# Query/key normalization in the second block: gain folded into the ScalarE PSUM drain, final multiply moved from VectorE to GpSimd

A Trainium2 kernel in raw Bass, reviewed for correctness before it was run.

## The reference

~~~python
import jax, jax.numpy as jnp
from jax import lax
import numpy as np
import math
D_MODEL = 1024
BATCH = 1
SEQ = 256
DEPTH = 1
CHUNK = 64
EPS = 1e-6
N_BRANCH = 2
CONV_DIM = D_MODEL
CONV_WIDTH = 3
SSM_EXPAND = 2
D_SSM = SSM_EXPAND * D_MODEL
SSM_HEAD_DIM = 64
SSM_HEADS = D_SSM // SSM_HEAD_DIM
SSM_GROUPS = 8
SSM_STATE = 128
SSM_CONV_WIDTH = 4
SSM_CONV_DIM = D_SSM + 2 * SSM_GROUPS * SSM_STATE
DT_MIN = 1e-3
DT_MAX = 1e-1
D_FF = 4 * D_MODEL
N_MOD = 6
def proj_sizes():
    return (N_BRANCH * D_MODEL,
            CONV_DIM, CONV_DIM, CONV_DIM,
            D_SSM,
            SSM_CONV_DIM,
            SSM_HEADS)
def rms_norm(x, w):
    xf = x.astype(jnp.float32)
    y = xf * lax.rsqrt(jnp.mean(xf * xf, axis=-1, keepdims=True) + EPS)
    return (y * w.astype(jnp.float32)).astype(x.dtype)
def causal_depthwise_conv(x, w):
    k = w.shape[0]
    return lax.conv_general_dilated(
        x, w[:, None, :].astype(x.dtype), window_strides=(1,), padding=((k - 1, 0),),
        dimension_numbers=('NWC', 'WIO', 'NWC'), feature_group_count=x.shape[-1])
def ssd_scan(x, a, b, c):
    bsz, seqlen, h, p = x.shape
    g, n = b.shape[-2:]
    r = h // g
    nc = seqlen // CHUNK
    def to_chunks(t):
        return jnp.moveaxis(t.reshape(bsz, nc, CHUNK, *t.shape[2:]), 1, 0)
    xs = (to_chunks(x.reshape(bsz, seqlen, g, r, p)),
          to_chunks(a.reshape(bsz, seqlen, g, r)),
          to_chunks(b), to_chunks(c))
    tril = jnp.tril(jnp.ones((CHUNK, CHUNK), dtype=bool))[None, :, :, None, None]
    def step(state, inp):
        xq, aq, bq, cq = inp
        a_cum = jnp.cumsum(aq, axis=1)
        seg = a_cum[:, :, None] - a_cum[:, None, :]
        decay = jnp.exp(jnp.where(tril, seg, -jnp.inf))
        scores = jnp.einsum('btgn,bsgn->btsg', cq, bq)
        y_diag = jnp.einsum('btsg,btsgr,bsgrp->btgrp', scores, decay, xq)
        y_off = jnp.einsum('btgn,bgrpn->btgrp', cq, state) * jnp.exp(a_cum)[..., None]
        to_end = jnp.exp(a_cum[:, -1:] - a_cum)
        new_state = (state * jnp.exp(a_cum[:, -1])[..., None, None]
                     + jnp.einsum('bsgn,bsgr,bsgrp->bgrpn', bq, to_end, xq))
        return new_state, y_diag + y_off
    state0 = jnp.zeros((bsz, g, r, p, n), jnp.float32)
    _, y = lax.scan(step, state0, xs)
    return jnp.moveaxis(y, 0, 1).reshape(bsz, seqlen, h, p)
def mixer_sublayer(u, w_in, conv_w, ssm_conv_w, ssm_conv_b, dt_bias, a_log, d_skip,
                   ssm_norm_w, w_conv_out, w_ssm_out, w_o):
    bsz, seqlen, _ = u.shape
    proj = u @ w_in
    split_at = [int(v) for v in np.cumsum(proj_sizes())[:-1]]
    gl, cb, cc, cx, z, xbc, dt = jnp.split(proj, split_at, axis=-1)
    y_conv = cb * causal_depthwise_conv(cc * cx, conv_w)
    p_conv = y_conv @ w_conv_out
    xbc = jax.nn.silu(causal_depthwise_conv(xbc, ssm_conv_w) + ssm_conv_b.astype(xbc.dtype))
    xbc = xbc.astype(jnp.float32)
    xs, bs, cs = jnp.split(xbc, [D_SSM, D_SSM + SSM_GROUPS * SSM_STATE], axis=-1)
    xs = xs.reshape(bsz, seqlen, SSM_HEADS, SSM_HEAD_DIM)
    bs = bs.reshape(bsz, seqlen, SSM_GROUPS, SSM_STATE)
    cs = cs.reshape(bsz, seqlen, SSM_GROUPS, SSM_STATE)
    dt = jax.nn.softplus(dt.astype(jnp.float32) + dt_bias.astype(jnp.float32))
    a = -jnp.exp(a_log.astype(jnp.float32))
    y = ssd_scan(xs * dt[..., None], dt * a, bs, cs)
    y = y + d_skip.astype(jnp.float32)[:, None] * xs
    y = y.reshape(bsz, seqlen, D_SSM) * jax.nn.silu(z.astype(jnp.float32))
    yg = y.reshape(bsz, seqlen, SSM_GROUPS, D_SSM // SSM_GROUPS)
    yg = yg * lax.rsqrt(jnp.mean(yg * yg, axis=-1, keepdims=True) + EPS)
    y = (yg.reshape(bsz, seqlen, D_SSM) * ssm_norm_w.astype(jnp.float32)).astype(u.dtype)
    p_ssm = y @ w_ssm_out
    g_conv, g_ssm = jnp.split(jax.nn.sigmoid(gl), 2, axis=-1)
    merged = g_conv * p_conv + g_ssm * p_ssm
    return merged @ w_o
def first_inputs(seed: int = 0) -> dict:
    key = jax.random.key(seed)
    ks = jax.random.split(key, 24)
    d_proj = sum(proj_sizes())
    f32 = jnp.float32
    def nrm(k, shape, scale):
        return jax.random.normal(k, shape, f32) * scale
    dt0 = jnp.exp(jax.random.uniform(ks[10], (DEPTH, SSM_HEADS), f32,
                                     np.log(DT_MIN), np.log(DT_MAX)))
    dt_bias = dt0 + jnp.log(-jnp.expm1(-dt0))
    return {
        "x": nrm(ks[0], (BATCH, SEQ, D_MODEL), 1.0),
        "c": nrm(ks[1], (BATCH, D_MODEL), 1.0),
        "w_ada": nrm(ks[2], (DEPTH, D_MODEL, N_MOD * D_MODEL), 0.5 * D_MODEL ** -0.5),
        "b_ada": nrm(ks[3], (DEPTH, N_MOD * D_MODEL), 0.02),
        "ln1": 1.0 + nrm(ks[4], (DEPTH, D_MODEL), 0.1),
        "ln2": 1.0 + nrm(ks[5], (DEPTH, D_MODEL), 0.1),
        "w_in": nrm(ks[6], (DEPTH, D_MODEL, d_proj), D_MODEL ** -0.5),
        "conv_w": nrm(ks[7], (DEPTH, CONV_WIDTH, CONV_DIM), CONV_WIDTH ** -0.5),
        "ssm_conv_w": nrm(ks[8], (DEPTH, SSM_CONV_WIDTH, SSM_CONV_DIM), SSM_CONV_WIDTH ** -0.5),
        "ssm_conv_b": nrm(ks[9], (DEPTH, SSM_CONV_DIM), 0.01),
        "dt_bias": dt_bias,
        "a_log": jnp.log(jax.random.uniform(ks[11], (DEPTH, SSM_HEADS), f32, 1.0, 16.0)),
        "d_skip": 1.0 + nrm(ks[12], (DEPTH, SSM_HEADS), 0.1),
        "ssm_norm_w": 1.0 + nrm(ks[13], (DEPTH, D_SSM), 0.1),
        "w_conv_out": nrm(ks[14], (DEPTH, CONV_DIM, D_MODEL), CONV_DIM ** -0.5),
        "w_ssm_out": nrm(ks[15], (DEPTH, D_SSM, D_MODEL), D_SSM ** -0.5),
        "w_o": nrm(ks[16], (DEPTH, D_MODEL, D_MODEL), D_MODEL ** -0.5),
        "w_up": nrm(ks[17], (DEPTH, D_MODEL, D_FF), D_MODEL ** -0.5),
        "w_down": nrm(ks[18], (DEPTH, D_FF, D_MODEL), D_FF ** -0.5),
        "final_norm": 1.0 + nrm(ks[19], (D_MODEL,), 0.1),
    }
def first_block(x, c, w_ada, b_ada, ln1, ln2, w_in, conv_w, ssm_conv_w, ssm_conv_b,
              dt_bias, a_log, d_skip, ssm_norm_w, w_conv_out, w_ssm_out, w_o,
              w_up, w_down, final_norm):
    bsz = x.shape[0]
    c_act = jax.nn.silu(c)
    for i in range(DEPTH):
        mod = (c_act @ w_ada[i] + b_ada[i]).reshape(bsz, N_MOD, D_MODEL)[:, :, None, :]
        shift1, scale1, gate1 = mod[:, 0], mod[:, 1], mod[:, 2]
        shift2, scale2, gate2 = mod[:, 3], mod[:, 4], mod[:, 5]
        u = rms_norm(x, ln1[i]) * (1.0 + scale1) + shift1
        mix = mixer_sublayer(u, w_in[i], conv_w[i], ssm_conv_w[i], ssm_conv_b[i], dt_bias[i],
                             a_log[i], d_skip[i], ssm_norm_w[i], w_conv_out[i],
                             w_ssm_out[i], w_o[i])
        x = x + gate1 * mix
        u2 = rms_norm(x, ln2[i]) * (1.0 + scale2) + shift2
        hid = jnp.square(jax.nn.relu(u2 @ w_up[i]))
        x = x + gate2 * (hid @ w_down[i])
    return rms_norm(x, final_norm)
HEAD_DIM = 64
FOX_HEADS = 8
DIFF_HEADS = 4
FOX_WIDTH = FOX_HEADS * HEAD_DIM
DIFF_WIDTH = DIFF_HEADS * 2 * HEAD_DIM
MIX_WIDTH = FOX_WIDTH + DIFF_WIDTH
IN_WIDTH = 3 * FOX_WIDTH + FOX_HEADS + 3 * DIFF_WIDTH
D_FF_2 = ((8 * D_MODEL // 3 + 255) // 256) * 256
BLOCK_Q = 128
def _rms(x, g):
    xf = x.astype(jnp.float32)
    y = xf * lax.rsqrt(jnp.mean(xf * xf, axis=-1, keepdims=True) + EPS)
    return (y * g.astype(jnp.float32)).astype(x.dtype)
def _to_blocks(t):
    b, h, s = t.shape[:3]
    nb = s // BLOCK_Q
    t = t.reshape((b, h, nb, BLOCK_Q) + t.shape[3:])
    return jnp.moveaxis(t, 2, 0)
def _from_blocks(t):
    nb, b, h, bq, d = t.shape
    return jnp.moveaxis(t, 0, 2).reshape(b, h, nb * bq, d)
def _fox_attention(q, k, v, log_f):
    s_len = q.shape[2]
    scale = 1.0 / math.sqrt(q.shape[-1])
    cum = jnp.cumsum(log_f, axis=-1)
    key_pos = jnp.arange(s_len)
    starts = jnp.arange(s_len // BLOCK_Q) * BLOCK_Q
    def one_block(args):
        qi, ci, st = args
        s = jnp.einsum('bhqd,bhkd->bhqk', qi, k, preferred_element_type=jnp.float32) * scale
        s = s + ci[..., :, None] - cum[..., None, :]
        qpos = st + jnp.arange(BLOCK_Q)
        mask = key_pos[None, :] <= qpos[:, None]
        p = jax.nn.softmax(jnp.where(mask, s, -jnp.inf), axis=-1)
        return jnp.einsum('bhqk,bhkd->bhqd', p.astype(v.dtype), v)
    out = lax.map(one_block, (_to_blocks(q), _to_blocks(cum), starts))
    return _from_blocks(out)
def _diff_attention(q1, q2, k1, k2, v, lam, slopes):
    s_len = q1.shape[2]
    scale = 1.0 / math.sqrt(q1.shape[-1])
    key_pos = jnp.arange(s_len)
    starts = jnp.arange(s_len // BLOCK_Q) * BLOCK_Q
    def one_block(args):
        q1i, q2i, st = args
        qpos = st + jnp.arange(BLOCK_Q)
        dist = (qpos[:, None] - key_pos[None, :]).astype(jnp.float32)
        alibi = -slopes[:, None, None] * dist
        mask = dist >= 0
        s1 = jnp.einsum('bhqd,bhkd->bhqk', q1i, k1, preferred_element_type=jnp.float32) * scale + alibi
        s2 = jnp.einsum('bhqd,bhkd->bhqk', q2i, k2, preferred_element_type=jnp.float32) * scale + alibi
        p = (jax.nn.softmax(jnp.where(mask, s1, -jnp.inf), axis=-1)
             - lam * jax.nn.softmax(jnp.where(mask, s2, -jnp.inf), axis=-1))
        return jnp.einsum('bhqk,bhkd->bhqd', p.astype(v.dtype), v)
    out = lax.map(one_block, (_to_blocks(q1), _to_blocks(q2), starts))
    return _from_blocks(out)
def _modulate(x, g, shift, scale):
    return _rms(x, g) * (1.0 + scale[:, None, :]) + shift[:, None, :]
def second_inputs(seed: int = 0) -> dict:
    key = jax.random.key(seed)
    ks = jax.random.split(key, 20)
    f32 = jnp.float32
    nrm = lambda k, shape, s: jax.random.normal(k, shape, f32) * s
    d = D_MODEL
    return {
        "x": nrm(ks[0], (BATCH, SEQ, d), 1.0),
        "c": nrm(ks[1], (BATCH, d), 1.0),
        "ln1_g": 1.0 + nrm(ks[2], (DEPTH, d), 0.02),
        "ln2_g": 1.0 + nrm(ks[3], (DEPTH, d), 0.02),
        "w_ada": nrm(ks[4], (DEPTH, d, 6 * d), 0.5 * d ** -0.5),
        "b_ada": nrm(ks[5], (DEPTH, 6 * d), 0.02),
        "w_in": nrm(ks[6], (DEPTH, d, IN_WIDTH), d ** -0.5),
        "b_f": 1.5 + nrm(ks[7], (DEPTH, FOX_HEADS), 0.1),
        "fox_qk_g": 1.0 + nrm(ks[8], (DEPTH, 2, HEAD_DIM), 0.02),
        "diff_qk_g": 1.0 + nrm(ks[9], (DEPTH, 2, HEAD_DIM), 0.02),
        "diff_lam": nrm(ks[10], (DEPTH, 4, HEAD_DIM), 0.1),
        "diff_norm_g": 1.0 + nrm(ks[11], (DEPTH, 2 * HEAD_DIM), 0.02),
        "w_out": nrm(ks[12], (DEPTH, MIX_WIDTH, d), MIX_WIDTH ** -0.5),
        "w_gate": nrm(ks[13], (DEPTH, d, D_FF_2), d ** -0.5),
        "w_up": nrm(ks[14], (DEPTH, d, D_FF_2), d ** -0.5),
        "w_down": nrm(ks[15], (DEPTH, D_FF_2, d), D_FF_2 ** -0.5),
    }
def second_block(x, c, ln1_g, ln2_g, w_ada, b_ada, w_in, b_f, fox_qk_g, diff_qk_g,
              diff_lam, diff_norm_g, w_out, w_gate, w_up, w_down):
    b, s, d = x.shape
    cond = jax.nn.silu(c)
    slopes = 2.0 ** (-8.0 * jnp.arange(1, DIFF_HEADS + 1, dtype=jnp.float32) / DIFF_HEADS)
    splits = np.cumsum([FOX_WIDTH, FOX_WIDTH, FOX_WIDTH, FOX_HEADS,
                        DIFF_WIDTH, DIFF_WIDTH]).tolist()
    for l in range(DEPTH):
        mod = cond @ w_ada[l] + b_ada[l]
        sh1, sc1, g1, sh2, sc2, g2 = jnp.split(mod, 6, axis=-1)
        h = _modulate(x, ln1_g[l], sh1, sc1)
        u = h @ w_in[l]
        fq, fk, fv, fg, dq, dk, dv = jnp.split(u, splits, axis=-1)
        heads = lambda t, n, hd: t.reshape(b, s, n, hd).transpose(0, 2, 1, 3)
        fq = _rms(heads(fq, FOX_HEADS, HEAD_DIM), fox_qk_g[l, 0])
        fk = _rms(heads(fk, FOX_HEADS, HEAD_DIM), fox_qk_g[l, 1])
        fv = heads(fv, FOX_HEADS, HEAD_DIM)
        log_f = jax.nn.log_sigmoid(fg.astype(jnp.float32) + b_f[l].astype(jnp.float32))
        log_f = log_f.transpose(0, 2, 1)
        fox_out = _fox_attention(fq, fk, fv, log_f)
        dq = dq.reshape(b, s, DIFF_HEADS, 2, HEAD_DIM).transpose(0, 2, 3, 1, 4)
        dk = dk.reshape(b, s, DIFF_HEADS, 2, HEAD_DIM).transpose(0, 2, 3, 1, 4)
        dq = _rms(dq, diff_qk_g[l, 0])
        dk = _rms(dk, diff_qk_g[l, 1])
        dv = heads(dv, DIFF_HEADS, 2 * HEAD_DIM)
        lam_init = 0.8 - 0.6 * math.exp(-0.3 * l)
        lv = diff_lam[l].astype(jnp.float32)
        lam = jnp.exp(jnp.sum(lv[0] * lv[1])) - jnp.exp(jnp.sum(lv[2] * lv[3])) + lam_init
        diff_out = _diff_attention(dq[:, :, 0], dq[:, :, 1], dk[:, :, 0], dk[:, :, 1], dv, lam, slopes)
        diff_out = _rms(diff_out, diff_norm_g[l]) * (1.0 - lam_init)
        mixed = jnp.concatenate([
            fox_out.transpose(0, 2, 1, 3).reshape(b, s, FOX_WIDTH),
            diff_out.transpose(0, 2, 1, 3).reshape(b, s, DIFF_WIDTH)], axis=-1)
        x = x + g1[:, None, :] * (mixed @ w_out[l])
        h2 = _modulate(x, ln2_g[l], sh2, sc2)
        y = (jax.nn.silu(h2 @ w_gate[l]) * (h2 @ w_up[l])) @ w_down[l]
        x = x + g2[:, None, :] * y
    return x
def setup_inputs(seed=0):
    out = dict(first_inputs(seed))
    for name, value in second_inputs(seed + 1).items():
        if name != "x":
            out[name + "_2"] = value
    return out
def reference(
    x, c, w_ada, b_ada, ln1, ln2, w_in, conv_w, ssm_conv_w, ssm_conv_b, dt_bias, a_log, d_skip,
    ssm_norm_w, w_conv_out, w_ssm_out, w_o, w_up, w_down, final_norm, c_2, ln1_g_2, ln2_g_2,
    w_ada_2, b_ada_2, w_in_2, b_f_2, fox_qk_g_2, diff_qk_g_2, diff_lam_2, diff_norm_g_2,
    w_out_2, w_gate_2, w_up_2, w_down_2,
):
    x = first_block(
        x, c, w_ada, b_ada, ln1, ln2, w_in, conv_w, ssm_conv_w, ssm_conv_b, dt_bias, a_log,
        d_skip, ssm_norm_w, w_conv_out, w_ssm_out, w_o, w_up, w_down, final_norm,
    )
    return second_block(
        x, c_2, ln1_g_2, ln2_g_2, w_ada_2, b_ada_2, w_in_2, b_f_2, fox_qk_g_2, diff_qk_g_2,
        diff_lam_2, diff_norm_g_2, w_out_2, w_gate_2, w_up_2, w_down_2,
    )
_drawn_inputs = setup_inputs
def setup_inputs(seed=0):
    import zlib
    import numpy as np
    out = dict(_drawn_inputs(seed))
    spreads = {}
    factors = {'ssm_conv_b': 8.0,
     'd_skip': 7.037,
     'ssm_norm_w': 3.275,
     'ln1_g_2': 8.0,
     'ln2_g_2': 8.0,
     'b_f_2': 8.0,
     'fox_qk_g_2': 8.0,
     'diff_qk_g_2': 8.0,
     'diff_lam_2': 3.197,
     'diff_norm_g_2': 26.428}
    for name, (base, spread) in spreads.items():
        noise = np.random.default_rng([zlib.crc32(name.encode()), seed]).standard_normal(out[name].shape)
        drawn = base * np.exp(spread * noise) if base else spread * noise
        out[name] = __import__('jax').numpy.asarray(drawn.astype(out[name].dtype))
    for name, factor in factors.items():
        out[name] = (out[name] * factor).astype(out[name].dtype)
    return out
~~~

## The kernel before

This version passed the check below.

Parts that the change does not touch are left out, as marked.

~~~python
from contextlib import ExitStack
import numpy as np
import concourse.bass as bass
from concourse import mybir
F32 = mybir.dt.float32
F32R = mybir.dt.float32r
I32 = mybir.dt.int32
ALU = mybir.AluOpType
ACT = mybir.ActivationFunctionType
AX_X = mybir.AxisListType.X
P = 128
T = 256
TT = T // P
NX = T + 2
D = 1024
KB = D // P
CW = 256
NB = CW // P
DSSM = 2 * D
HEADS = 32
GROUPS = 8
HD = 64
DFF1 = 4 * D
DFF2 = 2816
EPS = 1e-6
NEG = -1.0e30
LAM_INIT = 0.2
NRAW, NHL, NACC, NF = 3, 3, 3, 4
STAGGER = 448
C2_GAP = 4
DOUBLE = (18, 21, 24, 27, 30, 33, 36, 77)
NA0 = 2 * D // CW
NAT = 2
# ... lines 34 to 45 left out
def plan():
# ... lines 47 to 50 left out
    GL, CB, CC, CX, Z, XBC = 0, 2 * D, 3 * D, 4 * D, 5 * D, 5 * D + DSSM
# ... lines 52 to 128 left out
DT_PART = ("w_in", 0, D, 5 * D + 2 * DSSM + 2 * GROUPS * P, HEADS)
# ... lines 130 to 132 left out
N_VEC = 3 * HEADS + 8 + 4 * HD
# ... lines 134 to 155 left out
def build(nc, a, out):
    steps = plan()
    NS = len(steps)
# ... lines 159 to 164 left out
    QK_ORDER = [(s.kind, s.j) for s in steps if s.kind in ("dq", "dk", "fq", "fk")]
    X0, C0, Z0, I0 = (start_of[k] for k in ("xbc", "cc", "z", "dq"))
    SCAN0 = C0 + 1
    SOFT_AT = X0 + 5
    NCOL = 12 * KB - NB * NA0
# ... lines 170 to 172 left out
    UP_QUIET = range(start_of["wo"] + 1, U0 + 3)
# ... lines 174 to 186 left out
    LATE = {}
# ... lines 188 to 190 left out
    LATE_NORM = (1, 4)
    SUM_AT = (3, 7)
    GAIN_AT = {1: 1, 2: 2, 4: 3}
    NARROW, N_SETTLE = 32, 6
    N_AHEAD = 5
    SETTLE_AT = {start_of["gs"] + 2: "M4", U0 + 6: "M1", G0 + 5: "M1"}
    S_AT = {6: 0, 8: 1, 12: 2, 14: 3, 16: 4, 18: 5, 20: 6, 22: 7}
    T_AT = {9: 0, 12: 1, 15: 2, 17: 3, 19: 4, 20: 5, 21: 6, 22: 7, 23: 8, 24: 9, 25: 10, 26: 11}
    PV_AT = {20: (0,), 21: (1,), 22: (2,), 23: (3,), 25: (4, 5), 26: (6, 7), 27: (8, 9), 28: (10, 11)}
    FG = start_of["fg"]
    D_LAST = max(n for n in range(NS) if steps[n].kind == "dn")
    PAIRED = {start_of["wo"]: KB - 2, first["so", 0, 0]: KB - 2, U0 + 2: N_AHEAD, G0 + 2: N_AHEAD}
    LO_NB = 1
# ... lines 204 to 212 left out
    with ExitStack() as ctx, ExitStack() as programs:
        def sb(name, shape, dt=F32, stack=ctx):
            return stack.enter_context(nc.sbuf_tensor(name, shape, dt))
        sems = {}
        class Sems:
            def __call__(self, name):
                if name not in sems:
                    sems[name] = ctx.enter_context(nc.semaphore(name))
                return sems[name]
        S = Sems()
# ... lines 223 to 275 left out
        gain = sb("gain", [P, 5, KB])
        small = sb("small", [P, 16])
        ident = sb("ident", [P, P])
        ones = sb("ones", [P, P])
# ... lines 280 to 295 left out
        sq = sb("sq", [P, 4, T])
        rt = sb("rt", [P, 2, T])
        exb = sb("exb", [P, 3 * P])
        arena = ExitStack()
# ... lines 300 to 307 left out
        nmx = sb("nmx", [P, 2, 2])
        qr = rt[:, :, :].rearrange("p a b -> p (a b)")
        qt = sc[:, :, :].rearrange("p a b -> p (a b)")[:, 0:2 * T]
        rs = sb("rs", [P, 4, 2])
        rr = sb("rr", [P, 4, 2])
        EX = [ex[:, 0, :], ex[:, 1, :]] + [t_[:, :, :].rearrange("p a b -> p (a b)")[:, 0:3 * P] for t_ in (gt, cct)]
        EXS = [ex[:, 0, :], ex[:, 1, :], exb[:, :], qr[:, 0:3 * P]]
# ... lines 315 to 320 left out
        hb = par_all[:, 3 * P:3 * P + 3 * HEADS].rearrange("p (a b) -> p a b", b=HEADS)
        nega = sb("nega", [P, HEADS])
        dsk = sb("dsk", [P, HEADS // 2])
        bf = par_all[:, 3 * P + 3 * HEADS:3 * P + 3 * HEADS + 8]
        lamw = par_all[:, 3 * P + 3 * HEADS + 8:3 * P + N_VEC].rearrange("p (a b) -> p a b", b=HD)
        fcum = sb("fcum", [P, TT, 8])
        acc = [ctx.enter_context(nc.psum_tensor(f"acc{i}", [P, 512], F32)) for i in range(NACC)]
        M0, M1, M2, M3, M4 = (ctx.enter_context(nc.psum_tensor(f"m{i}", [P, 512], F32)) for i in range(5))
        Z_BANK = [(M1, "M1"), (M2, "M2"), (M3, "M3"), (M0, "M0")]
        BANK = {f"acc{i}": b for i, b in enumerate(acc)} | {"M0": M0, "M1": M1, "M2": M2, "M3": M3, "M4": M4}
        PV_BANK = ["M4"] * 4 + ["M4", "M1", "M2", "M0"]
        ln_cols, ada_b = par[:, 0, 0:16], par[:, 0, 16:112]
        conv_w, norm_w, final_w = par[:, 1, 0:24], par[:, 1, 24:40], par[:, 1, 40:48]
        ln2_cols, ssm_b, qk_gain, dn_gain = par[:, 1, 48:64], par[:, 1, 64:96], par[:, 1, 96:100], par[:, 1, 100:101]
        ssm_w = par[:, 2, :]
        SH = [mod[:, 0:8], mod[:, 24:32], None, mod[:, 48:56], mod[:, 72:80]]
        SCL = [mod[:, 8:16], mod[:, 32:40], None, mod[:, 56:64], mod[:, 80:88]]
        GATE = [mod[:, 16:24], mod[:, 40:48], mod[:, 64:72], mod[:, 88:96]]
        LN = [ln_cols[:, 0:8], ln_cols[:, 8:16], None, ln2_cols[:, 0:8], ln2_cols[:, 8:16]]
        NORM_U = [U1, U2, None, U3, U4]
        NEG_LAM = small[:, 0:1]
        def dest(i):
            for base, hi, lo, n0 in ((HID2, hidh, hidl, 0), (U4, uh, ul, 0), (MX, mxh, mxl, None), (U3, uh, ul, 0),
                                     (HID, hidh, hidl, 0), (U2, uh, ul, 0), (MG, ych, ycl, 0), (YS, ysh, ysl, 0),
                                     (YC, ych, ycl, 0), (U1, uh, ul, 0)):
                if i >= base:
                    b = i - base
                    if n0 is None:
                        b = (b + 4) % 8
                    return hi[:, b, :], lo[:, b, :]
        def operands(base):
            return {U1: (uh, ul), YC: (ych, ycl), YS: (ysh, ysl), MG: (ych, ycl), U2: (uh, ul), HID: (hidh, hidl),
                    U3: (uh, ul), MX: (mxh, mxl), U4: (uh, ul), HID2: (hidh, hidl)}[base]
        def raw_of(n):
            if n == 0:
                return first_w[:, :, :]
            return raw[:, (n - 1) % NRAW, 0:steps[n].kts, 0:steps[n].cols]
        def raw_name(n):
            return f"raw_in{(n - 1) % NRAW}" if n else "first_in"
        def wait_raw(eng, n):
            eng.wait_ge(S(raw_name(n)), 16 * ((n - 1) // NRAW + 1) if n else 16)
        N_FIRST = 7
        N_CONST = 29
        def drained(s, nb):
            i = NB * s.j + nb
            if s.kind in ("dq", "dk", "fq", "fk"):
                return "qk_raw", NB * QK_ORDER.index((s.kind, s.j)) + nb + 1
            return {
# ... lines 369 to 375 left out
        ROOT = {0: 1, 1: 2, 2: 3, 4: 5}
        SUMS = {0: KB, 1: KB + 1, 2: KB + 2, 4: KB + 4}
# ... lines 378 to 394 left out
        def pv_bank(c):
            return PV_BANK[c if c < 4 else 4 + (c - 4) // 2]
        def Q_BANK(jq):
            return ("M4", M4) if jq == 2 else ("M0", M0)
        def split_late(n):
            return I0 <= n < start_of["o2"]
# ... lines 401 to 453 left out
        def _(pool):
# ... lines 455 to 463 left out
            disti = ex[:, 1, :].bitcast(I32)
            pool.iota(disti[:, 0:P], pattern=[[1, P]], base=0, channel_multiplier=-1).then_inc(S("pc"), 1)
            pool.iota(disti[:, P:3 * P], pattern=[[1, T]], base=-P, channel_multiplier=-1).then_inc(S("pc"), 1)
            pool.wait_ge(S("pc"), 10)
            pool.affine_select(out=ident[:, :], in_=ident[:, :], compare_op=ALU.not_equal, fill=1.0, base=0,
# ... lines 469 to 472 left out
            pool.wait_ge(S("pc"), 13)
            pool.affine_select(out=tri[:, :], in_=tri[:, :], compare_op=ALU.is_ge, fill=0.0, base=0,
                               pattern=[[1, T]], channel_multiplier=-1).then_inc(S("pc"), 1)
            pool.affine_select(out=mask_st[:, :], in_=mask_st[:, :], compare_op=ALU.is_ge, fill=NEG, base=0,
                               pattern=[[1, P]], channel_multiplier=-1).then_inc(S("pc"), 1)
            pool.tensor_copy(distf, disti).then_inc(S("pc"), 1)
            pool.wait_ge(S("pc"), 16)
            for dst, src in ((mask_ts, mask_ts[:, :]), (dist_ts, distf)):
                pool.affine_select(out=dst[:, 0:P], in_=src[:, 0:P], compare_op=ALU.is_ge, fill=NEG, base=0,
                                   pattern=[[-1, P]], channel_multiplier=1).then_inc(S("pc"), 1)
                pool.affine_select(out=dst[:, P:3 * P], in_=src[:, P:3 * P], compare_op=ALU.is_ge, fill=NEG, base=P,
                                   pattern=[[-1, T]], channel_multiplier=1).then_inc(S("pc"), 1)
            pool.memset(eps[:, 1:2], EPS * EPS).then_inc(S("pc"), 1)
# ... lines 486 to 498 left out
            def add_squares(n, b):
                for x in range(2 if n == 2 else 1):
# ... lines 501 to 506 left out
                    else:
                        first = rt[:, x, :]
                        pool.wait_ge(S("sq_added"), added_at(n, b - 1, x) + 1)
                    pool.tensor_tensor(rt[:, x, :], first, sq[:, k % 4, :], ALU.add).then_inc(S("sq_added"), 1)
            def lo_part(i):
                hi, lo = dest(i)
# ... lines 513 to 517 left out
                        lo_part(MX + c)
                for c in PV_AT.get(at, ()):
                    if c >= 4 and c % 2:
                        lo_part(MX + 4 + (c - 4) // 2)
            def gx_lo(norm, b):
                k = LATE_NORM.index(norm)
                c = k * KB + b
                pool.wait_ge(S("gx_hi"), c + 1)
                if b == 0:
                    pool.wait_ge(S("sh_hi"), k + 1)
                    pool.tensor_tensor(gxl[:, :, T:NX], SH[norm].unsqueeze(2).to_broadcast([P, KB, 2]),
                                       gxh[:, :, T:NX].bitcast(F32), ALU.subtract)
                pool.tensor_tensor(gxl[:, b, 0:T], cct[:, b % 2, :], gxh[:, b, 0:T].bitcast(F32), ALU.subtract)\
                    .then_inc(S("gx_lo"), 1)
            pool.wait_ge(S("xroot"), 1)
            pool.wait_ge(S("ada_sum"), NB)
            for b in range(KB):
                pool.tensor_tensor(uf[:, b, :], xT[:, b, :], rt[:, 0, :], ALU.mult).then_inc(S("f_ready"), 1)
                if b:
                    lo_part(U1 + b - 1)
            lo_part(U1 + KB - 1)
            for n in range(NS):
                s = steps[n]
                for nb in range(NB):
                    if split_late(n):
                        attn_slot(NB * (n - I0) + nb)
                    if s.kind == "cb":
                        lo_part(YC + NB * s.j + nb)
                    q = NB * (n - SCAN0) + nb
                    if 0 <= q < HEADS:
                        pool.wait_ge(S("exp_done"), q + 1)
                        pool.wait_ge(S("sc_done"), q // 4 + 1)
                        pool.tensor_tensor(EXS[q % 4], EXS[q % 4], sc[:, q // 4 % 2, :], ALU.mult).then_inc(S("mul_done"), 1)
                zs = n - Z0
                if 1 <= zs < 9:
                    k = 2 * (zs % 2)
                    pool.wait_ge(S("zsq"), NB * zs)
                    pool.tensor_tensor(sq[:, k, :], sq[:, k, :], sq[:, k + 1, :], ALU.add).then_inc(S("zpair"), 1)
                if 0 <= zs < 8:
                    for nb in range(NB):
                        b = NB * zs + nb
                        pool.wait_ge(S("sz_done"), b + 1)
                        pool.wait_ge(S("yadd_done"), b + 1)
                        pool.tensor_tensor(xs[:, b, :], xs[:, b, :], gt[:, nb, :], ALU.mult).then_inc(S("yz_done"), 1)
                for b in z_blocks(zs):
                    lo_part(YS + b)
                if s.kind == "so" and s.last:
                    for nb in range(NB):
                        lo_part(MG + NB * s.j + nb)
                for kind, norm in (("wo", 1), ("dn", 2), ("o2", 4)):
                    if s.kind == kind and s.last:
                        for nb in range(NB):
                            if 1 <= NB * s.j + nb < KB - 1:
                                add_squares(norm, NB * s.j + nb)
                            if norm in LATE_NORM:
                                gx_lo(norm, NB * s.j + nb)
                if s.kind == "up" and s.j == 0:
                    for i in range(U2, HID):
                        lo_part(i)
                if s.kind == "up":
                    for nb in range(NB):
                        lo_part(HID + NB * s.j + nb)
                if s.kind == "dq" and s.j == 0:
                    for i in range(U3, MX):
                        lo_part(i)
                if n == FG + 2:
                    pool.wait_ge(S("nlf_done"), 1)
                    pool.tensor_copy(fcum_t[2 * HEADS:P, :], ident[2 * HEADS:P, 0:1].to_broadcast([P - 2 * HEADS, 3 * P]))\
                        .then_inc(S("fcum_zero"), 1)
                if s.kind == "fv" and s.j == 1:
                    for at in last_slots:
                        attn_slot(at)
                if s.kind == "gt" and s.j == 0:
                    for i in range(U4, HID2):
                        lo_part(i)
                if s.kind == "u2":
                    for nb in range(NB):
                        lo_part(HID2 + NB * s.j + nb)
        @block.scalar
        def _(act):
            def split_hi(n):
                s = steps[n]
                wait_raw(act, n)
                if n - NHL >= NAT:
                    wait_step(act, n - NHL)
                act.activation(w_hi[:, n % NHL, 0:s.kts, 0:s.cols], raw_of(n), ACT.Copy)\
                   .then_inc(S("hi_ready"), 1)
            def hi_part(i, shift=None):
                hi, _ = dest(i)
                x = fr[:, i % NF, :]
                act.wait_ge(S("f_ready"), i + 1)
                if shift is None:
                    act.activation(hi, x, ACT.Copy).then_inc(S("act_hi"), 1)
                else:
                    act.activation(hi, x, ACT.Identity, bias=shift)
                    act.activation(x, x, ACT.Identity, bias=shift).then_inc(S("act_hi"), 1)
            def x_square(n, b):
                if n == 0:
# ... lines 616 to 618 left out
                for x in range(2 if n == 2 else 1):
# ... lines 620 to 623 left out
                    if x:
                        ins = act.activation(sq[:, k % 4, :], xT[:, b, :], ACT.Square, scale=final_w[:, b:b + 1])
                    else:
                        ins = act.activation(sq[:, k % 4, :], xT[:, b, :], ACT.Square)
# ... lines 628 to 630 left out
            def inverse_root(dst, sums, n, done):
                link(act.activation(dst, sums, ACT.Ln, bias=eps[:, 0:1], scale=1.0 / n))
                act.activation(dst, dst, ACT.Exp, scale=-0.5).then_inc(S(done), 1)
            def x_root(n):
                act.wait_ge(S("xsum_done"), SUMS[n])
                if n == 2:
                    link(act.activation(mx[:, 0:T], M3[:, T:2 * T], ACT.Ln, bias=eps[:, 1:2], scale=1.0 / D))
                    act.activation(mx[:, 0:T], mx[:, 0:T], ACT.Exp, scale=-0.5).then_inc(S("xroot"), 1)
                    act.wait_ge(S("xsum_done"), SUMS[2] + 1)
                    inverse_root(sq[:, 0, :], M4[:, 0:T], D, "xroot")
                else:
                    inverse_root(mx[:, 0:T] if n else rt[:, 0, :], M4[:, 0:T], D, "xroot")
            def gx_hi(norm, b):
                k = LATE_NORM.index(norm)
                c, m = k * KB + b, norm
                if b == 0:
                    act.wait_ge(S("gains"), GAIN_AT[norm])
                    act.activation(gxh[:, :, T:NX], SH[m].unsqueeze(2).to_broadcast([P, KB, 2]), ACT.Copy)\
                       .then_inc(S("sh_hi"), 1)
                if b >= 2:
                    act.wait_ge(S("gx_lo"), c - 1)
                act.activation(gxh[:, b, 0:T], xT[:, b, :], ACT.Identity, scale=gain[:, m, b:b + 1])
                act.activation(cct[:, b % 2, :], xT[:, b, :], ACT.Identity, scale=gain[:, m, b:b + 1])\
                   .then_inc(S("gx_hi"), 1)
# ... lines 655 to 666 left out
            def log1p_exp_parts(w, z, k):
                act.wait_ge(S(("dt_z", "fg_z")[k]), 1)
                link(act.activation(w[:, 0, :], z, ACT.Abs))
                act.activation(w[:, 1, :], w[:, 0, :], ACT.Exp, scale=-1.0).then_inc(S("sp_e"), 1)
                act.wait_ge(S("sp_w"), k + 1)
                act.activation(w[:, 3, :], w[:, 2, :], ACT.Ln).then_inc(S("sp_ln"), 1)
# ... lines 673 to 682 left out
            act.wait_ge(S("lam_dots"), 1)
            act.activation(small[:, 4:6], small[:, 2:4], ACT.Exp).then_inc(S("lam_exp"), 1)
            for b in range(KB):
                if b == KB - 1:
# ... lines 687 to 694 left out
            def attn_slot(at):
                if at in T_AT:
                    c = T_AT[at]
                    act.wait_ge(S("tr_done"), c + 1)
                    act.activation(pt[:, c, :], M3[:, 0:3 * P], ACT.Copy).then_inc(S("pt_done"), 1)
                if at - 1 in S_AT:
                    p = S_AT[at - 1]
# ... lines 702 to 735 left out
            for n in range(NS):
# ... lines 737 to 739 left out
                if n == 1:
                    act.wait_ge(S("dt_in"), 16)
                    act.activation(dt_hi[:, :, :], dt_raw[:, :, :], ACT.Copy).then_inc(S("dt_hi"), 1)
                if n == D_LAST - 1 or (s.kind, s.j) in (("wo", 2), ("o2", 2)) and s.last:
                    log_exp_table()
# ... lines 745 to 755 left out
                for nb in range(NB):
                    bank = BANK[s.banks[nb]]
                    ps, free = bank[:, 0:T], S(drained(s, nb)[0])
                    late = LATE.get(n)
                    if late is not None:
                        late = NB * late + nb
                        ps = stg[:, nb, 0:T]
                    drift = 0.0 if late is None else stg[:, nb, T:T + 1]
                    takes = s.last and s.kind in ("xbc", "cc", "gc", "z", "gs", "up", "dq", "dk", "fq", "fk", "fv",
                                                  "dv", "gt")
                    if takes and late is not None:
# ... lines 767 to 771 left out
                    if s.kind == "xbc":
                        i = NB * s.j + nb
                        fb = (i + 16) % 32
                        if i >= 2:
                            act.wait_ge(S("silu_done"), i - 1)
                        act.activation(cv[:, i % 2, :], ps, ACT.Identity, bias=ssm_b[:, fb:fb + 1],
                                       scale=ssm_w[:, 96 + fb:97 + fb]).then_inc(S("cv_init"), 1)
                    if s.kind == "cc":
                        if s.j:
                            act.wait_ge(S("cx_in"), NB * (s.j - 1) + nb + 1)
                        act.activation(cct[:, nb, :], ps, ACT.Copy).then_inc(free, 1)
                    if s.kind in ("gc", "gs"):
                        c = (4 * (s.kind == "gs") + s.j) * NB + nb
                        if c >= NB:
                            act.wait_ge(S("gate_used"), c - NB + 1)
                        if c >= 4:
                            act.wait_ge(S("yz_done"), 16)
                        act.activation(gt[:, nb, :], ps, ACT.Sigmoid).then_inc(free, 1)
                    if s.kind == "z":
                        i = NB * s.j + nb
                        if i >= 2:
                            act.wait_ge(S("yz_done"), i - 1)
                        else:
                            act.wait_ge(S("gate_used"), 4)
                        act.activation(gt[:, nb, :], ps, ACT.Silu).then_inc(free, 1)
                    if s.kind == "up":
                        i = NB * s.j + nb
                        if i >= 2:
                            act.wait_ge(S("f_ready"), HID + i - 1)
                        act.activation(gt[:, nb, :], ps, ACT.Relu, bias=drift).then_inc(S("relu"), 1)
                    if s.kind == "gt":
                        i = NB * s.j + nb
                        if i >= 2:
                            act.wait_ge(S("f_ready"), HID2 + i - 1)
                        act.activation(gt[:, nb, :], ps, ACT.Silu, bias=drift).then_inc(free, 1)
                    if s.kind in ("dq", "dk", "fq", "fk"):
                        b = {"dq": 0, "dk": 4, "fq": 8, "fk": 12}[s.kind] + NB * s.j + nb
                        if nb == 0 and QK_ORDER.index((s.kind, s.j)):
                            act.wait_ge(S("qsum_done"), QK_ORDER.index((s.kind, s.j)))
                        act.activation(sq[:, 2 + nb, :], ps, ACT.Square).then_inc(S("qsq"), 1)
                        act.activation(qk[:, b, :], ps, ACT.Copy).then_inc(free, 1)
                    if s.kind in ("fv", "dv"):
                        o = (4 * (s.kind == "dv")) * P + s.j * CW
                        act.activation(v[:, nb, o:o + CW], ps, ACT.Copy).then_inc(free, 1)
                    prev = steps[n - 1].kind if n else ""
                    if nb == 0 and prev in ("dq", "dk", "fq", "fk"):
                        jq += 1
                        act.wait_ge(S("qsum_done"), jq)
                        if jq > 1:
                            act.wait_ge(S("qk_done"), NB * (jq - 1))
                        inverse_root(qr, Q_BANK(jq)[1][:, :], HD, "qroot")
                    if X0 <= n and NB * (n - X0) + nb - 1 in range(32):
                        i = NB * (n - X0) + nb - 1
                        fb = (i + 16) % 32
                        dst = xs[:, fb, :] if fb < 16 else bct[:, fb - 16, :]
                        act.wait_ge(S("conv_done"), i + 1)
                        act.activation(dst, cv[:, i % 2, :], ACT.Silu).then_inc(S("silu_done"), 1)
                    if takes and pending:
                        hi_part(pending.pop())
                    base = {"cb": YC, "so": MG, "up": HID, "u2": HID2}.get(s.kind)
                    if base is not None and s.last:
                        pending.append(base + NB * s.j + nb)
                    for kind, norm in (("wo", 1), ("dn", 2), ("o2", 4)):
                        if s.kind == kind and s.last:
# ... lines 836 to 839 left out
                    if 0 <= q < HEADS:
                        if q % 4 == 0:
# ... lines 842 to 845 left out
                            if g >= 2:
                                act.wait_ge(S("mul_done"), 4 * (g - 1))
                            act.activation(sc[:, g % 2, :], M3[:, 0:3 * P], ACT.Copy).then_inc(S("sc_done"), 1)
                        if q == 0:
                            act.wait_ge(S("nac_done"), 1)
# ... lines 851 to 865 left out
                    if n == 4 and nb == 0:
                        act.wait_ge(S("dt_mm"), 1)
                        act.activation(gt[0:HEADS, 0, :], M0[0:HEADS, 0:T], ACT.Copy).then_inc(S("dt_t"), 1)
                    if n == FG + 1 and nb == 0:
                        act.wait_ge(S("acc_ready"), steps[FG].g + NB)
                        act.activation(cv[0:8, 0, :], BANK[steps[FG].banks[0]][0:8, 0:T], ACT.Copy).then_inc(S("fg_t"), 1)
                    if n == FG + 3 and nb == 1:
                        act.wait_ge(S("fc_done"), 1)
                        act.activation(fcum_t[0:2 * HEADS, P:3 * P], M4[0:2 * HEADS, T:2 * T], ACT.Copy)\
                           .then_inc(S("fcum_hi"), 1)
                    if n == SOFT_AT + 2 and nb == 0:
                        act.wait_ge(S("ac_done"), 1)
                        act.activation(cum_t[0:2 * HEADS, 0:T], M3[0:2 * HEADS, T:2 * T], ACT.Copy).then_inc(S("cum_hi"), 1)
                if n == SOFT_AT:
                    log1p_exp_parts(dtr[:, 1:6, :], dtr[:, 0, :], 0)
# ... lines 881 to 901 left out
        def _(pe):
            free = {}
            def take(bank):
                if bank in free:
                    pe.wait_ge(S(free[bank][0]), free[bank][1])
            pe.wait_ge(S("pc"), N_FIRST)
            def x_sum_ahead():
# ... lines 909 to 956 left out
            def product_part(n, nb, i):
                s = steps[n]
                H, L = operands(s.act)
# ... lines 960 to 1035 left out
            def scan_slot(q):
                if q % 4 == 0 and q < HEADS:
# ... lines 1038 to 1041 left out
                    B, C = bct[:, g, :], bct[:, GROUPS + g, :]
# ... lines 1043 to 1077 left out
            def attn_slot(at):
                if at in S_AT:
                    p = S_AT[at]
                    pe.wait_ge(S("qk_done"), 4 * (p // 2 + 1))
                    if p:
                        pe.wait_ge(S("l_done"), 2 * p)
                    fox = p >= 4
                    q, k = (qk[:, 8 + p - 4, :], qk[:, 12 + p - 4, :]) if fox else (qk[:, p, :], qk[:, 4 + p, :])
                    if fox:
                        pe.wait_ge(S("fcum_done"), 2)
                        pe.wait_ge(S("fcum_zero"), 1)
                        for r, bank in enumerate((M1, M2)):
                            f = 2 * (p - 4) + r
# ... lines 1091 to 1140 left out
            for n in range(NS):
                s = steps[n]
                for nb in range(NB):
# ... lines 1144 to 1164 left out
                    if nb == 0 and n and steps[n - 1].kind in ("dq", "dk", "fq", "fk"):
                        jq += 1
                        name, bank = Q_BANK(jq)
                        take(name)
                        pe.wait_ge(S("qsq"), NB * jq)
                        pe.matmul(bank[:, :], blk64[:, :], sq[:, 2:4, :].rearrange("p a b -> p (a b)"), start=True, stop=True)\
                          .then_inc(S("qsum_done"), 1)
# ... lines 1172 to 1215 left out
        def _(dve):
# ... lines 1217 to 1280 left out
            dve.tensor_reduce(small[:, 2:3], lamw[:, 0, :], AX_X, ALU.add)
            dve.tensor_reduce(small[:, 3:4], lamw[:, 2, :], AX_X, ALU.add).then_inc(S("lam_dots"), 1)
            link(dve.tensor_scalar(small[:, 6:7], qk_gain[:, 0:1], HD ** -0.5, None, ALU.mult))
            link(dve.tensor_scalar(small[:, 7:8], qk_gain[:, 2:3], HD ** -0.5, None, ALU.mult))
# ... lines 1285 to 1302 left out
            def attn_slot(at):
# ... lines 1304 to 1332 left out
                if at in S_AT:
                    for m in (2 * S_AT[at], 2 * S_AT[at] + 1):
                        b = m % 2
                        bank = (M1, M2)[b]
                        L = seg[:, b, :]
# ... lines 1338 to 1357 left out
            for n in range(NS):
# ... lines 1359 to 1376 left out
                for nb in range(NB):
# ... lines 1378 to 1402 left out
                    if s.kind == "xbc":
# ... lines 1404 to 1406 left out
                        for tap in (2, 1, 0):
# ... lines 1408 to 1411 left out
                            if tap:
                                link(ins)
                        ins.then_inc(free, 1)
                        if nb == 1 and n == 1:
                            dve.wait_ge(S("dt_hi"), 1)
# ... lines 1417 to 1434 left out
                    if s.kind == "cx":
# ... lines 1436 to 1439 left out
                        dve.wait_ge(S("cc_out"), b + 1)
                        dve.tensor_tensor(stg[:, nb, 3:T + 3], ps, cct[:, nb, :], ALU.mult).then_inc(free, 1)
                        dve.wait_ge(free, b + 1)
                        link(dve.tensor_scalar(cv[:, nb, :], stg[:, nb, 3:T + 3], conv_w[:, 16 + b:17 + b], None, ALU.mult))
                        link(dve.scalar_tensor_tensor(cv[:, nb, :], stg[:, nb, 2:T + 2], conv_w[:, 8 + b:9 + b],
# ... lines 1445 to 1447 left out
                    if s.kind == "cb":
# ... lines 1449 to 1451 left out
                        dve.wait_ge(S("cx_done"), NB * s.j + nb + 1)
                        dve.tensor_tensor(f, ps, cv[:, nb, :], ALU.mult).then_inc(S("f_ready"), 1)
                    if s.kind == "co":
                        ready()
                        dve.wait_ge(S("gate"), NB * s.j + nb + 1)
                        dve.tensor_tensor(mc[:, NB * s.j + nb, :], ps, gt[:, nb, :], ALU.mult).then_inc(S("gate_used"), 1)
                    if s.kind == "so" and s.last:
                        ready()
                        dve.wait_ge(S("gate"), 8 + NB * s.j + nb + 1)
                        dve.tensor_tensor(cv[:, nb, :], ps, gt[:, nb, :], ALU.mult).then_inc(S("gate_used"), 1)
                        dve.wait_ge(S("gate_used"), 8 + NB * s.j + nb + 1)
                        i = MG + NB * s.j + nb
                        dve.tensor_tensor(f_slot(i), cv[:, nb, :], mc[:, NB * s.j + nb, :], ALU.add)\
                           .then_inc(S("f_ready"), 1)
                    for kind, gate in (("wo", 0), ("dn", 1), ("o2", 2), ("d2", 3)):
                        if s.kind == kind and s.last:
                            ready()
                            b = NB * s.j + nb
                            dve.scalar_tensor_tensor(xT[:, b, :], ps, GATE[gate][:, b:b + 1], xT[:, b, :], ALU.mult,
                                                     ALU.add).then_inc(S("x_ready"), 1)
                    if n == D_LAST and nb == 0:
                        split_lo(n + 2)
                    if s.kind == "up":
                        i = HID + NB * s.j + nb
                        dve.wait_ge(S("relu"), NB * s.j + nb + 1)
                        if late is None:
                            dve.tensor_tensor(f_slot(i), ps, gt[:, nb, :], ALU.mult).then_inc(S("f_ready"), 1)
                        else:
                            late_f(i, nb)
                        if n == U0 + 2 and nb == NB - 1:
                            split_lo(n + 2)
                    if s.kind == "u2":
                        i = HID2 + NB * s.j + nb
                        ready()
                        dve.wait_ge(S("silu_g"), NB * s.j + nb + 1)
                        if late is None:
                            dve.tensor_tensor(f_slot(i), ps, gt[:, nb, :], ALU.mult).then_inc(S("f_ready"), 1)
                        else:
                            dve.wait_ge(S("late_ready"), late + 1)
                            late_f(i, nb)
                    q = NB * (n - SCAN0) + nb
                    if 0 <= q < HEADS + 2:
                        yadd_slot(q)
                    prev = steps[n - 1] if n else None
                    if n == I0 + 1 and nb == LO_NB:
                        split_lo(n + 2)
                    if nb == 1 and prev and prev.kind in ("dq", "dk", "fq", "fk"):
                        jq += 1
                        dve.wait_ge(S("qroot"), jq)
                        ins = dve.scalar_tensor_tensor(qt, Q_BANK(jq)[1][:, :], HD * EPS, qr, ALU.add, ALU.mult)
                        ins.then_inc(S("qsum_read"), 1)
                        dve.wait_ge(S("qsum_read"), jq)
                        link(dve.scalar_tensor_tensor(qt, qt, -0.5 / HD, qr, ALU.mult, ALU.mult))
                        link(dve.scalar_tensor_tensor(qr, qt, 1.5, qr, ALU.add, ALU.mult))
                        base, gcol = {"dq": (0, small[:, 7:8]), "dk": (4, qk_gain[:, 3:4]), "fq": (8, small[:, 6:7]),
                                      "fk": (12, qk_gain[:, 1:2])}[prev.kind]
                        for half in range(NB):
                            b = base + NB * prev.j + half
                            dve.scalar_tensor_tensor(qk[:, b, :], qk[:, b, :], gcol, rt[:, half, :], ALU.mult, ALU.mult)\
                               .then_inc(S("qk_done"), 1)
                    if split_late(n):
                        attn_slot(NB * (n - I0) + nb)
                    if n == FG + 3 and nb == 1:
                        dve.wait_ge(S("fcum_hi"), 1)
                        dve.tensor_scalar(fcum[:, :, :].rearrange("p a b -> p (a b)"), M4[:, 0:16], -1.0, None, ALU.mult)\
                           .then_inc(S("fcum_done"), 1)
                        low = fcum_t[HEADS:2 * HEADS, P:3 * P]
                        link(dve.tensor_tensor(low, M4[HEADS:2 * HEADS, T:2 * T], low.bitcast(F32), ALU.subtract))
                        dve.tensor_copy(fcum_t[0:2 * HEADS, 0:P], fcum_t[0:2 * HEADS, P:2 * P].bitcast(F32))\
                           .then_inc(S("fcum_done"), 1)
                    if split_late(n) and n != I0 + 1 and nb == LO_NB:
                        split_lo(n + 2)
                    if n == SOFT_AT + 2 and nb == 0:
                        dve.wait_ge(S("cum_hi"), 1)
                        dve.tensor_scalar(nac[:, :, :].rearrange("p a b -> p (a b)"), M3[:, 0:TT * HEADS], -1.0, None,
                                          ALU.mult).then_inc(S("nac_done"), 1)
                        low = cum_t[HEADS:2 * HEADS, 0:T]
                        link(dve.tensor_tensor(low, M3[HEADS:2 * HEADS, T:2 * T], low.bitcast(F32), ALU.subtract))
                        dve.tensor_copy(cum_t[0:2 * HEADS, T:3 * P], cum_t[0:2 * HEADS, P:T].bitcast(F32)).then_inc(S("cum_done"), 1)
                if n == SOFT_AT:
                    softplus(dtr[:, 1:6, :], dtr[:, 0, :], 0, 1.0)
# ... lines 1533 to 1574 left out
def kernel(**inputs):
# ... lines 1576 to 1596 left out
    for name, x in laid.items():
        x = _np.ascontiguousarray(x)
        arrays[f"in_{name}"] = x
        args[name] = nc.dram_tensor(f"in_{name}", x.shape, _mybir.dt.from_np(x.dtype), kind="ExternalInput").ap()
    out = nc.dram_tensor("out", (P, KB * T), F32, kind="ExternalOutput").ap()
# ... lines 1602 to 1605 left out
~~~

## The change

The change takes work off VectorE during the attention projections. The per-partition q/k gain becomes the `scale` operand of the ScalarE activation that already drains the projection from PSUM. The multiply by the inverse root moves to GpSimd, which is nearly idle in those steps. VectorE now stops after refining `qr` and signals `qr_done`. GpSimd produces `qk_done`, and extra waits fence its partial-partition fill of `fcum_t`.

~~~diff
--- before.py
+++ after.py
@@ -338,8 +338,10 @@
         GATE = [mod[:, 16:24], mod[:, 40:48], mod[:, 64:72], mod[:, 88:96]]
         LN = [ln_cols[:, 0:8], ln_cols[:, 8:16], None, ln2_cols[:, 0:8], ln2_cols[:, 8:16]]
         NORM_U = [U1, U2, None, U3, U4]
         NEG_LAM = small[:, 0:1]
+        QK_BASE = {"dq": 0, "dk": 4, "fq": 8, "fk": 12}
+        QK_GAIN = {"dq": small[:, 7:8], "dk": qk_gain[:, 3:4], "fq": small[:, 6:7], "fk": qk_gain[:, 1:2]}
         def dest(i):
             for base, hi, lo, n0 in ((HID2, hidh, hidl, 0), (U4, uh, ul, 0), (MX, mxh, mxl, None), (U3, uh, ul, 0),
                                      (HID, hidh, hidl, 0), (U2, uh, ul, 0), (MG, ych, ycl, 0), (YS, ysh, ysl, 0),
                                      (YC, ych, ycl, 0), (U1, uh, ul, 0)):
@@ -535,11 +537,19 @@
                 pool.tensor_tensor(uf[:, b, :], xT[:, b, :], rt[:, 0, :], ALU.mult).then_inc(S("f_ready"), 1)
                 if b:
                     lo_part(U1 + b - 1)
             lo_part(U1 + KB - 1)
+            jq = 0
             for n in range(NS):
                 s = steps[n]
                 for nb in range(NB):
+                    prev = steps[n - 1] if n else None
+                    if nb == 1 and prev and prev.kind in QK_BASE:
+                        jq += 1
+                        pool.wait_ge(S("qr_done"), jq)
+                        for half in range(NB):
+                            b = QK_BASE[prev.kind] + NB * prev.j + half
+                            pool.tensor_tensor(qk[:, b, :], qk[:, b, :], rt[:, half, :], ALU.mult).then_inc(S("qk_done"), 1)
                     if split_late(n):
                         attn_slot(NB * (n - I0) + nb)
                     if s.kind == "cb":
                         lo_part(YC + NB * s.j + nb)
@@ -581,10 +591,12 @@
                     for i in range(U3, MX):
                         lo_part(i)
                 if n == FG + 2:
                     pool.wait_ge(S("nlf_done"), 1)
+                    pool.wait_ge(S("qk_done"), NB * jq)
                     pool.tensor_copy(fcum_t[2 * HEADS:P, :], ident[2 * HEADS:P, 0:1].to_broadcast([P - 2 * HEADS, 3 * P]))\
                         .then_inc(S("fcum_zero"), 1)
+                    pool.wait_ge(S("fcum_zero"), 1)
                 if s.kind == "fv" and s.j == 1:
                     for at in last_slots:
                         attn_slot(at)
                 if s.kind == "gt" and s.j == 0:
@@ -804,13 +816,13 @@
                         if i >= 2:
                             act.wait_ge(S("f_ready"), HID2 + i - 1)
                         act.activation(gt[:, nb, :], ps, ACT.Silu, bias=drift).then_inc(free, 1)
                     if s.kind in ("dq", "dk", "fq", "fk"):
-                        b = {"dq": 0, "dk": 4, "fq": 8, "fk": 12}[s.kind] + NB * s.j + nb
+                        b = QK_BASE[s.kind] + NB * s.j + nb
                         if nb == 0 and QK_ORDER.index((s.kind, s.j)):
                             act.wait_ge(S("qsum_done"), QK_ORDER.index((s.kind, s.j)))
                         act.activation(sq[:, 2 + nb, :], ps, ACT.Square).then_inc(S("qsq"), 1)
-                        act.activation(qk[:, b, :], ps, ACT.Copy).then_inc(free, 1)
+                        act.activation(qk[:, b, :], ps, ACT.Identity, scale=QK_GAIN[s.kind]).then_inc(free, 1)
                     if s.kind in ("fv", "dv"):
                         o = (4 * (s.kind == "dv")) * P + s.j * CW
                         act.activation(v[:, nb, o:o + CW], ps, ACT.Copy).then_inc(free, 1)
                     prev = steps[n - 1].kind if n else ""
@@ -1501,15 +1513,9 @@
                         ins = dve.scalar_tensor_tensor(qt, Q_BANK(jq)[1][:, :], HD * EPS, qr, ALU.add, ALU.mult)
                         ins.then_inc(S("qsum_read"), 1)
                         dve.wait_ge(S("qsum_read"), jq)
                         link(dve.scalar_tensor_tensor(qt, qt, -0.5 / HD, qr, ALU.mult, ALU.mult))
-                        link(dve.scalar_tensor_tensor(qr, qt, 1.5, qr, ALU.add, ALU.mult))
-                        base, gcol = {"dq": (0, small[:, 7:8]), "dk": (4, qk_gain[:, 3:4]), "fq": (8, small[:, 6:7]),
-                                      "fk": (12, qk_gain[:, 1:2])}[prev.kind]
-                        for half in range(NB):
-                            b = base + NB * prev.j + half
-                            dve.scalar_tensor_tensor(qk[:, b, :], qk[:, b, :], gcol, rt[:, half, :], ALU.mult, ALU.mult)\
-                               .then_inc(S("qk_done"), 1)
+                        dve.scalar_tensor_tensor(qr, qt, 1.5, qr, ALU.add, ALU.mult).then_inc(S("qr_done"), 1)
                     if split_late(n):
                         attn_slot(NB * (n - I0) + nb)
                     if n == FG + 3 and nb == 1:
                         dve.wait_ge(S("fcum_hi"), 1)
~~~

## The check

The check is the build for the chip, then a run in the instruction-level simulator with its race detector on. The run must end, and the outputs must be finite and agree with the reference within bounds. The ways it can end:

A. it passes
B. a data race: two accesses to the same memory (SBUF, PSUM or DRAM) that nothing orders, a PSUM bank conflict among them
C. a semaphore race: a wait that different increments can meet, or an increment or clear that is not ordered with a wait and can change what the wait sees
D. deadlock or hang: instructions wait on each other for ever, whether the build finds the cycle, the simulator stops, or the run times out
E. NaN or inf turns up in an output or on the way
F. wrong values: finite, but they differ from the reference by more than the check allows
G. a read of memory that was never written or still holds another tile's data, or an access out of bounds
H. the build refuses the kernel: no space, an operand or instruction that the hardware rules do not allow, or a check of the builder such as low-precision accumulation
I. the chip stops the program with an error

## The review, before the run

**`qk`.** ScalarE writes each block once with `ACT.Identity, scale=QK_GAIN[s.kind]`. GpSimd then rescales it in place and TensorE reads it for the scores.
- GpSimd waits `qr_done >= jq`. VectorE raised that after `dve.wait_ge(S("qroot"), jq)`, and ScalarE raised `qroot` after its drains of that projection. The old VectorE read relied on the same ScalarE order, so the chain only gains one hop.
- TensorE still waits `qk_done` at `4 * (p // 2 + 1)`, which is 4, 8, 12 and 16. Eight q/k steps times two increments give 16, all from GpSimd in the same order.

**`rt` / `qr`.** ScalarE writes it (Ln, Exp), VectorE refines it in place, and GpSimd reads both halves.
- The next ScalarE write waits `qk_done >= NB * (jq - 1)`. That now means GpSimd has finished reading and, through `qr_done`, that VectorE has finished writing.
- - After the eighth group, the next visible writer is `add_squares` for `o2`.
- An attention-phase use of `rt` in the elided lines would start after PV at slot 20. TensorE's wait for 16 precedes that in its own stream.

**`qt` (in `sc`).** Only VectorE touches it here. The last refinement lost its `link`, but no later VectorE instruction in view reads its result. The next group's read of `qr` follows ScalarE's rewrite, which is ordered as above.

**Gains.** `small[:, 6:8]` is written by linked VectorE instructions at setup. ScalarE has waited on many later VectorE signals (`conv_done`, for example) before `dq`. `qk_gain` was read by those same setup instructions, so it has landed. The table maps `dq`, `dk`, `fq` and `fk` to the old columns and bases.

**Deadlock.** GpSimd now blocks at (n, nb=1) on VectorE's (n, nb=1).
- VectorE's `attn_slot(at)` consumes scores at `S_AT`, so the old kernel already needed every group's multiply in an earlier slot. The last one therefore falls by slot 19, ahead of `S_AT[20] = 6`.
- GpSimd multiplies before its own `attn_slot` in that half-step. Its visible attention work follows PV, which starts at slot 20, so no `lo_part(MX...)` stands in front of a multiply.
- `lo_part(U3...)` runs at the end of step I0, before the first multiply at I0+1.
- At `FG + 2` GpSimd waits `nlf_done`. By then it has issued every multiply through that step, so VectorE's softmax slots up to there can finish.
- `qk_done >= NB * jq` in that place waits only for instructions already issued. The wait on `fcum_zero` follows its own increment.

**GpSimd ordering.** The Trainium skill's GPSIMD Engine Reference says consecutive Pool instructions are not a barrier between its cores. The `fcum_t` fill covers only partitions 64 to 127, and it is now fenced on both sides. The new multiplies cover all partitions, and each core reads only its own. No new GpSimd-to-GpSimd read after write appears.

**Semaphores.** `qr_done` has one producer (VectorE, 8 increments) and one consumer. `qk_done` moved wholly to GpSimd, so no count mixes engines. The `qk_raw` and `qsum_read` counts are unchanged.

**Build rules.** GpSimd touches only SBUF, and both inputs start at partition 0. The old code read `qk` without a bitcast, unlike the F32R tiles, so it appears to be plain F32. `Identity` with a per-partition `scale` is already used in `gx_hi`, and from PSUM in the `xbc` drain. The ScalarE: Activation LUTs page lists identity among the fillers in every table set, so the ln/exp set holds it.

**Numerics.** The old expression was `(qk * gain) * rt`. The new one multiplies in the same order with an fp32 intermediate. The squares still come from the raw PSUM value, so the root does not see the gain.

**Names.** `jq` and `prev` are local to the GpSimd function, and `QK_GAIN` follows the definitions it needs.

**Least trusted place.** The `FG + 2` fill beside the new multiplies, together with any elided use of `rt` or `sc` that leaned on VectorE's own order. Neither shows a concrete gap.

A 88%, B 4%, C 2%, D 3%, E 0.5%, F 1%, G 0.5%, H 0.8%, I 0.2%.

Forecast: A

## The result

The version passed the check. It also gave the right result on a Trainium2 chip.

## An earlier try

An earlier version of this change failed with a data race:

~~~text
RaceCondition: Serialization hazard (Pool instruction with Q7 core 4 reading SBUF partitions 64-79 then Pool instruction with Q7 core 0 reading SBUF partitions 64-79): the earlier instruction is Pool instruction #219 and engine Pool is only synchronized with Pool instructions through #217 when the current instruction issues; two Q7 cores both reading, or both writing, the same 16 SBUF partitions at the same time can corrupt data and hang the Pool engine (seen on trn2 hardware). Make the Pool engine wait for the earlier instruction's completion before it issues the current one.
Earlier instruction:
I-1002 :  PL TensorTensor out=[dt.float32@qk_set+768:[[4096, 128], [1, 256]]] in=[dt.float32@qk_set+768:[[4096, 128], [1, 256]], dt.float32@rt_set+256:[[512, 128], [1, 256]]] op=AluOpType.mult  update:S[qk_done]++1
Current instruction:
I-1004 :  PL TensorCopy wait:S[nlf_done]>=1 out=[dt.float32r@fcum_t_set+24576:[[384, 64], [1, 384]]] in=[dt.float32@ident_set+8192:[[128, 64], [0, 384]]]  update:S[fcum_zero]++1
~~~

From that version to this one:

~~~diff
--- before.py
+++ after.py
@@ -586,20 +586,22 @@
                         lo_part(i)
                 if s.kind == "up":
                     for nb in range(NB):
                         lo_part(HID + NB * s.j + nb)
                 if s.kind == "dq" and s.j == 0:
                     for i in range(U3, MX):
                         lo_part(i)
                 if n == FG + 2:
                     pool.wait_ge(S("nlf_done"), 1)
+                    pool.wait_ge(S("qk_done"), NB * jq)
                     pool.tensor_copy(fcum_t[2 * HEADS:P, :], ident[2 * HEADS:P, 0:1].to_broadcast([P - 2 * HEADS, 3 * P]))\
                         .then_inc(S("fcum_zero"), 1)
+                    pool.wait_ge(S("fcum_zero"), 1)
                 if s.kind == "fv" and s.j == 1:
                     for at in last_slots:
                         attn_slot(at)
                 if s.kind == "gt" and s.j == 0:
                     for i in range(U4, HID2):
                         lo_part(i)
                 if s.kind == "u2":
                     for nb in range(NB):
                         lo_part(HID2 + NB * s.j + nb)
~~~

## Which parts matter

Each of these was run through the same check:

- the change without its part at lines 542 to 542 (from `if split_late(n):`) of the kernel before: deadlocked ("DeadlockException: Deadlock detected! / simulate(): machine quiescent with 54 timeline(s) still parked — deadlock: /   core 0 I-12049: parked on SemWait { wait: SyncWait { sync_type: semaphore, id: 183, ant_name: Some("qroot"), wait_mode: sem_ge_imm, wait_value: Some(2), wait_reg: None }, receive_overhead_ns: 7 }")
- the change without its part at lines 585 to 587 (from `pool.tensor_copy(fcum_t[2 * HEADS:P, :], ident[2 * HEADS:P, 0:1].to_br`) of the kernel before: failed with a data race ("RaceCondition: Serialization hazard (Pool instruction with Q7 core 4 reading SBUF partitions 64-79 then Pool instruction with Q7 core 0 reading SBUF partitions 64-79): the earlier instruction is Pool instruction #219 and engine Pool is only synchronized with Pool instructions through #217 when the current instruction issues; two Q7 cores both reading, or both writing, the same 16 SBUF partitions at the same time can corrupt data and hang the Pool engine (seen on trn2 hardware). Make the Pool engine wait for the earlier instruction's completion before it ")
- the change without its part at lines 812 to 1511 (from `act.activation(qk[:, b, :], ps, ACT.Copy).then_inc(free, 1)`) of the kernel before: deadlocked ("DeadlockException: Deadlock detected! / simulate(): machine quiescent with 58 timeline(s) still parked — deadlock: /   core 0 I-1001: parked on DeviceAcquire { device: Engine { engine: Pool, component: WAIT_STAGE }, role: OTHER, parts: DeviceParts { mask: 65535, mode: 0 } }")

## Why

**The risky place is the `fcum_t` fill on GpSimd.** The earlier try had everything except two waits around it and failed. The run without the part at lines 585 to 587 failed with the same message.

The message is not about a data dependency. The earlier instruction reads `qk_set` and `rt_set` and writes `qk_set`. The later one reads `ident_set` and writes `fcum_t_set`. They share no bytes.

What they share is partitions. The multiply covers all 128 partitions, so core 4 reads 64-79. The fill is `fcum_t[2 * HEADS:P, :]`, 64 partitions from 64 on, and the message has core 0 reading 64-79. So, by the tool's account, a core's partitions are not fixed across the two instructions: in the narrower one that starts at 64, core 0 serves 64-79.

The old waits did not cover this. The message says GpSimd was synchronized only through #217, while #219 is the offending multiply. `pool.wait_ge(S("nlf_done"), 1)` concerns the forget gate, and no visible line makes it depend on the latest `qk` multiplies. The chain that does reach back is ScalarE's `act.wait_ge(S("qk_done"), NB * (jq - 1))`, then `qroot`, then `qr_done`. It covers earlier groups but not the group just issued.

`pool.wait_ge(S("qk_done"), NB * jq)` closes that gap, since it counts every multiply issued so far. `pool.wait_ge(S("fcum_zero"), 1)` does the mirror job for later full-width GpSimd work. The runs removed both waits together, so whether the second alone is needed is not run.

**The semaphore handover.** Eight q/k steps with `NB` = 2 give 16 increments of `qk_done`. TensorE waits for 4, 8, 12 and 16, as before.

The run without the multiplies (line 542) shows who depends on them. In group 1 ScalarE skips its `qk_done` wait and raises `qroot` to 1. In group 2 it reaches `act.wait_ge(S("qk_done"), NB * (jq - 1))`, that is 2, before `inverse_root`. Nobody increments `qk_done`, so `qroot` stays at 1. VectorE stands at `dve.wait_ge(S("qroot"), jq)` with `jq` = 2, which matches the printed wait value.

The run without the ScalarE and VectorE part shows the other direction. GpSimd comes to `pool.wait_ge(S("qr_done"), jq)`, and the old VectorE code never raises `qr_done`. The message shows an instruction queued for GpSimd's wait stage; it does not name the semaphore of the holder.

**Reuse of `rt`.** ScalarE's next `inverse_root` overwrites `qr`, a view of `rt`. Its `qk_done` wait was satisfied by VectorE's multiplies and is now satisfied by GpSimd's. So it still means the last reader has finished. Had `qk_done` stayed on VectorE's last refinement, ScalarE could have overwritten `rt` under GpSimd's read (not run).

`qr_done` is attached to the final `qr` instruction itself. On the one before, GpSimd could have read an unrefined root (not run).

**Values.** `scale=QK_GAIN[s.kind]` puts the same gain on the same block before the same multiply. The square still reads `ps`, so the root is unchanged. The message prints `qk_set` and `rt_set` as `dt.float32`, so no rounding dtype enters. No run isolates the gain fold, because its part was removed together with VectorE's. Apart from reading the code, its evidence is the pass and the right result on the chip.

Omitted lines with other uses of `rt` or `sc` cannot be judged from the printed code; for them the evidence is that the whole version passed.

## On a chip

This version also gave the right result on a Trainium2 chip, but one right run does not exclude an overlap that depends on timing. The tool message says two Q7 cores both reading, or both writing, the same 16 partitions at the same time can corrupt data and hang the Pool engine, and the Trainium skill's GPSIMD Engine Reference says a core can start the next instruction while others are still on the previous one. Whether the version without the two waits misbehaves on a chip is not shown.

## The review in hindsight

The forecast of a pass was right. The deciding step was under "GpSimd ordering": the fill "covers only partitions 64 to 127, and it is now fenced on both sides". The fill was also named as the least trusted place, and it is where the earlier try failed.

The reason given there was incomplete. The paragraph closes with "No new GpSimd-to-GpSimd read after write appears". That is true, but the hazard was not a read after write. It was two cores reading the same 16 partitions of different tensors, because the 64-partition fill is served from core 0 while the full-width multiply uses core 4 there. The review did not say what the two waits protect, and its read-after-write test alone would have passed the earlier try as well.

The counts of `qk_done`, the reuse of `rt` through `NB * (jq - 1)`, and the step-by-step deadlock argument agree with the runs.

## What to carry to other kernels

When work moves onto GpSimd, compare each new instruction's partition range with those of its neighbours on that engine. If a full-width instruction and one that starts at a later partition can be in flight together, two cores can touch the same 16 partitions even though no tensor is shared. Fence the narrow one with completion waits, look at the neighbours after it as well as those before it, and check that those waits count the most recent instruction and not only older ones. When a semaphore's producer moves to another engine, follow each waiter on it and count the first trip that needs an increment.
